# A change to a kernel

A Trainium2 kernel in Tile for eight cores. Each change is traced through the code before it is run; then its result is given, and at the end why.

## The inputs

From the reference program:

~~~python
D_MODEL = 1024
BATCH = 1
SEQ = 512
DEPTH = 2
CHUNK = 64
N_EVEN = (DEPTH + 1) // 2
N_ODD = DEPTH // 2
D_MIX = D_MODEL
D_A = D_MIX // 2
A_HEADS = 8
A_HEAD_DIM = D_A // A_HEADS
A_CONV = 4
LRU_C = 8.0
D_B = D_MIX // 2
B_GROUPS = 8
B_GROUP_DIM = D_B // B_GROUPS
SGU_BLOCK = 128
N_HEADS = 16
HEAD_DIM = D_MODEL // N_HEADS
N_PREV_CHUNKS = 8
BAND = (N_PREV_CHUNKS + 1) * CHUNK
MAX_REL = 256
N_REL = 2 * MAX_REL + 1
D_FF = 2752
FFN_CONV = 3
EPS = 1e-6
NEG_INF = -1e30
kernel_name = "hybrid_rglru_sgu_bandattn_convffn"
~~~

The reference program's inputs, by name, type and shape, before any split over the cores:

~~~text
x: bfloat16 [1, 512, 1024]
norm_ab: bfloat16 [1, 1024]
w_in_ab: bfloat16 [1, 1024, 2048]
lru_conv_w: bfloat16 [1, 4, 512]
lru_conv_b: bfloat16 [1, 512]
lru_gate_r_w: bfloat16 [1, 8, 64, 64]
lru_gate_r_b: bfloat16 [1, 512]
lru_gate_i_w: bfloat16 [1, 8, 64, 64]
lru_gate_i_b: bfloat16 [1, 512]
lru_lambda: bfloat16 [1, 512]
sgu_ln_g: bfloat16 [1, 512]
sgu_ln_b: bfloat16 [1, 512]
sgu_w: bfloat16 [1, 8, 128, 128]
sgu_b: bfloat16 [1, 8, 128]
w_out_ab: bfloat16 [1, 1024, 1024]
norm_attn: bfloat16 [1, 1024]
w_qkv: bfloat16 [1, 1024, 3072]
rel_bias: bfloat16 [1, 16, 513]
w_o: bfloat16 [1, 1024, 1024]
norm_ffn: bfloat16 [2, 1024]
ffn_w_up: bfloat16 [2, 1024, 5504]
ffn_conv_w: bfloat16 [2, 3, 5504]
ffn_conv_b: bfloat16 [2, 5504]
ffn_w_down: bfloat16 [2, 2752, 1024]
norm_final: bfloat16 [1024]
~~~

## The kernel

This version passes the check below. Parts that the changes do not touch are left out, as marked.

~~~python
from concourse import mybir
import concourse.bass as bass
from concourse.masks import make_identity
ALL8 = ("core_a", "core_b", "hbm")
GROUPS = [list(range(8))]
PIECES = [(0, 256), (256, 512)]
T = 512
KT = 8
FF = 344
FFT = [128, 128, 88]
PAD = 4
LRU_C = 8.0
EPS = 1e-6
BF = mybir.dt.bfloat16
F16 = mybir.dt.float16
# ... lines 16 to 42 left out
class K:
    def __init__(self, tc, ins, outs):
        self.tc = tc
        self.nc = tc.nc
        self.ins = {k: v[:] for k, v in ins.items()}
# ... lines 48 to 62 stand in the diff
        nc.scalar.copy(rb[:, PAD + s : PAD + e], psb[:])
    def load(self):
        nc, ins = self.nc, self.ins
        W = self.wpool
        dma = nc.sync.dma_start
        x = ins["x"][0]
        self.xin = W.tile([128, 4, 1024], BF, name="xin")
        self.w_in = W.tile([128, KT, 256], BF, name="w_in")
        self.w_in16 = W.tile([128, KT, 256], F16, name="w_in16")
        self.w_out = W.tile([128, KT, 128], BF, name="w_out")
        self.w_o = W.tile([128, KT, 128], BF, name="w_o")
        self.w_qkv = W.tile([128, KT, 3, 128], BF, name="w_qkv")
        self.w_up = [W.tile([128, KT, 2, FF], BF, name=f"w_up{l}") for l in range(2)]
        self.w_dn = [W.tile([128, 3, KT, 128], BF, name=f"w_dn{l}") for l in range(2)]
        self.xs = W.tile([128, 4, 128], BF, name="xs")
        self.prA = W.tile([8, 128], BF, name="prA")
# ... lines 79 to 84 left out
        self.relraw = W.tile([2, 513], BF, name="relraw")
        self.reltab = W.tile([2, 640], BF, name="reltab")
        self.relr = W.tile([128, 2, 512], BF, name="relr")
        self.relw = W.tile([128, 2, 512], BF, name="relw")
        prA, prB = self.prA, self.prB
        adma = nc.scalar.dma_start
        nc.vector.memset(prA[:], 0.0)
        nc.vector.memset(prB[:], 0.0)
# ... lines 93 to 109 stand in the diff
        g(out=self.gates[64:65, 0, :], in_=ins["lru_gate_r_b"])
        g(out=self.gates[64:65, 1, :], in_=ins["lru_gate_i_b"])
        g(out=self.sguw[:], in_=ins["sgu_w"][0, 0])
        g(out=self.bsrow[:], in_=ins["sgu_b"][0])
        g(out=self.lnb_b[:], in_=ins["sgu_ln_b"].broadcast_to([128, 64]))
        dma(
# ... lines 116 to 118 left out
        dma(out=prB[48:49, :], in_=ins["norm_attn"])
        dma(out=prB[49:51, :], in_=ins["norm_ffn"])
        dma(out=prB[51:52, :], in_=ins["norm_final"].unsqueeze(0))
        wo = ins["w_out_ab"][0]
        dma(out=self.w_out[0:64, :, :], in_=wo[0:512, :].rearrange("(r p) c -> p r c", p=64))
        dma(out=self.w_out[64:128, :, :], in_=wo[512:1024, :].rearrange("(r p) c -> p r c", p=64))
        cw = ins["ffn_conv_w"].rearrange("l k (g c) -> (l k g) c", g=2)
        cb = ins["ffn_conv_b"].rearrange("l (g c) -> (l g) c", g=2)
        for t in range(3):
# ... lines 128 to 166 stand in the diff
        self.ident = W.tile([128, 128], BF, name="ident")
        make_identity(nc, self.ident[:])
        self.ident16 = W.tile([128, 128], F16, name="ident16")
        nc.gpsimd.tensor_copy(self.ident16[:], self.ident[:])
        self.powc = W.tile([128, 1], F32, name="powc")
        nc.gpsimd.memset(self.powc[:, 0:1], -0.5)
        self.tiny = W.tile([64, 1], F32, name="tiny")
        nc.gpsimd.memset(self.tiny[:], 1e-30)
        self.ones = W.tile([128, 128], BF, name="ones")
        nc.gpsimd.memset(self.ones[:], 1.0)
        self.mean1 = W.tile([128, 1], BF, name="mean1")
        nc.gpsimd.memset(self.mean1[:], 1.0 / 1024)
        self.ones_r = W.tile([128, 128], F32R, name="ones_r")
        nc.gpsimd.memset(self.ones_r[:].bitcast(F32), 1.0)
        self.xT = W.tile([128, KT, PAD + T], BF, name="xT")
        nc.gpsimd.memset(self.xT[:, :, 0:PAD], 0.0)
        self.rb = [W.tile([128, PAD + T], F32, name=f"rb{i}") for i in range(2)]
        for b in self.rb:
            nc.gpsimd.memset(b[:, 0:PAD], 0.0)
        self.ac = W.tile([65, T], F16, name="ac")
        nc.gpsimd.memset(self.ac[64:65, :], 1.0)
        for st in range(2):
            nc.gpsimd.memset(self.x_recv[st][0][:, :, 0:1], 0.0)
# ... lines 190 to 207 stand in the diff
        pa = self.pa
        sp = W.tile([64, 8], F32, name="sp")
        lam = pa[0:64, 5:6]
# ... lines 211 to 217 stand in the diff
        nc.vector.tensor_tensor(sp[:, 6:7], sp[:, 4:5], sp[:, 2:3], ALU.add)
# ... lines 219 to 230 stand in the diff
        )
        self.sguC = W.tile([128, 128], F32, name="sguC")
        nc.vector.tensor_copy(self.sguC[64:128, :], psc[64:128, :])
# ... lines 234 to 244 stand in the diff
        nc.vector.tensor_scalar(self.pc[:, 1:48:2], self.pc[:, 1:48:2], 0.5, None, ALU.mult)
    def prep_bias(self):
        nc = self.nc
        flip = self.wpool.tile([128, 128], BF, name="flip")
        nc.gpsimd.memset(flip[:], 0.0)
        nc.gpsimd.affine_select(
            out=flip[:], in_=flip[:], compare_op=ALU.not_equal, fill=1.0, base=-127,
# ... lines 252 to 300 stand in the diff
        n = e - s
        nt = n // 128
        xT = self.xT
        st = {}
        psv = self.ps.tile([128, nt, 64], F32, tag="acc", bufs=2, name="psv")
        for t in range(nt):
            for k in range(KT):
                nc.tensor.matmul(
                    psv[:, t, :],
                    lhsT=xT[:, k, PAD + s + t * 128 : PAD + s + (t + 1) * 128],
                    rhs=self.w_in16[:, k, 192:256],
# ... lines 312 to 324 stand in the diff
                start=k == 0, stop=k == KT - 1,
            )
        self.mx[j] = dict(psv=psv, psz=psz, psg=psg)
    def mixer_v(self, j, rstd):
        nc = self.nc
        s, e = PIECES[j]
        n = e - s
        nt = n // 128
        st = self.mx[j]
        W = self.work
        gv = W.tile([128, nt, 64], F32, tag="gv", name="gv")
        for t in range(nt):
            nc.scalar.activation(gv[:, t, :], st["psv"][:, t, :], AF.Gelu_apprx_tanh, scale=rstd[:, t : t + 1])
# ... lines 338 to 345 stand in the diff
        n = e - s
        st = self.mx[j]
        W = self.work
        rb, pa = self.rb[1], self.pa
# ... lines 350 to 368 stand in the diff
        s, e = PIECES[j]
        n = e - s
# ... lines 371 to 377 stand in the diff
        nc.scalar.activation(th[:], psr[:], AF.Tanh, scale=0.5)
# ... lines 379 to 394 stand in the diff
        nc.vector.scalar_tensor_tensor(ia[:], a[:], 1.0, ix[:], ALU.add, ALU.mult)
        u = W.tile([64, n], F32, tag="lu", bufs=1, name="lu")
        nc.vector.tensor_tensor(u[:], ia[:], sq[:], ALU.mult)
        h = self.hs
        init = 0.0 if s == 0 else h[:, s - 1 : s]
# ... lines 400 to 405 stand in the diff
        n = e - s
        nt = n // 128
        W = self.work
        st = self.mx[j]
        mv = self.small.tile([128, nt, 2], F32, tag="mv", name="mv")
        rv = self.ln_recv[j][:].rearrange("p r (t f) -> p r t f", f=6)
        for t in range(nt):
            nc.vector.bn_aggr(mv[:, t, :], rv[:, :, t, :])
        rstd = self.small.tile([128, nt], F32, tag="lnr", name="lnr")
        nc.vector.tensor_scalar(rstd[:], mv[:, :, 1], EPS, None, ALU.add)
        self.rstd(rstd[:], rstd[:])
        vn = W.tile([128, nt, 64], F16, tag="vn", name="vn")
        for t in range(nt):
# ... lines 419 to 425 stand in the diff
            )
        y = self.ypay[j]
        m = W.tile([128, n], F32, tag="sgm", name="sgm")
        nc.vector.scalar_tensor_tensor(
            m[64:128, :].rearrange("p (t i) -> p t i", i=128),
            psm[64:128, :].rearrange("p (t i) -> p t i", i=128),
            self.pa[64:128, 6:7],
            self.sguC[64:128, :].unsqueeze(1).broadcast_to([64, nt, 128]),
            ALU.mult,
# ... lines 435 to 441 stand in the diff
    def bcast(self, recv, src):
        sem = self.sem()
# ... lines 444 to 450 stand in the diff
        n = e - s
# ... lines 452 to 458 stand in the diff
        n = e - s
        nt = n // 128
        xr = self.xres[:, s:e]
        nc.vector.tensor_tensor(xr, xr, ps[:], ALU.add)
        g = self.pc[:, gcol : gcol + 1]
# ... lines 464 to 470 stand in the diff
                start=True, stop=True,
            )
        if stage < 3:
            nc.vector.tensor_scalar(pay[:, 0 : n // 2].bitcast(BF), xr, g, None, ALU.mult)
# ... lines 475 to 488 stand in the diff
        n = e - s
        nt = n // 128
        recv = self.x_recv[stage][j]
        ss = self.small.tile([128, nt], F32, tag="nss", name="nss")
        nc.vector.tensor_reduce(
            ss[:], recv[:, :, 1 + n // 2 : 1 + n // 2 + nt].rearrange("p r t -> p t r"), AX.X, ALU.add
        )
        rstd = self.small.tile([128, nt], F32, tag="nrs", name="nrs")
        self.rstd(rstd[:], ss[:])
# ... lines 498 to 557 stand in the diff
        n = e - s
        ps = self.ps.tile([128, n], F32, tag="acc", bufs=2, name="psd")
        for t in range(3):
            m = FFT[t]
            recv = self.h_recv[l][j][t]
            for r in range(8):
                nc.tensor.matmul(
# ... lines 565 to 571 stand in the diff
        n = e - s
        rb = self.rb[stage % 2][:, PAD + s : PAD + e]
        xg = self.x_recv[stage][j]
        for i, dst in enumerate((self.qT, self.kT)):
            ps = self.ps.tile([128, n], F32, tag="acc", bufs=2, name="psqk")
            for k in range(KT):
                nc.tensor.matmul(
                    ps[:], lhsT=self.w_qkv[:, k, i, :], rhs=xg[:, k, 1 : 1 + n // 2].bitcast(BF),
# ... lines 580 to 586 stand in the diff
            ps = self.ps.tile([128, 128], F32, tag="acc", bufs=2, name="psv2")
            tt = t - s // 128
            for k in range(KT):
                nc.tensor.matmul(
                    ps[:], lhsT=xg[:, k, 1 + tt * 64 : 1 + (tt + 1) * 64].bitcast(BF), rhs=self.w_qkv[:, k, 2, :],
# ... lines 592 to 640 stand in the diff
        n = e - s
        nt = n // 128
        recv = self.x_recv[3][j]
        rstd = self.norm_stats(j, 3)
        for t in range(nt):
            fo = self.work.tile([128, 8, 128], BF, tag="asb", name="fo")
            nc.vector.tensor_scalar(
                fo[:], recv[:, :, 1 + t * 64 : 1 + (t + 1) * 64].bitcast(BF), rstd[:, t : t + 1], None, ALU.mult
            )
            nc.sync.dma_start(
                out=self.out[0, s + t * 128 : s + (t + 1) * 128, :], in_=fo[:].rearrange("p r c -> p (r c)")
            )
    def build(self):
        tc, nc = self.tc, self.nc
        NP = len(PIECES)
        self.nsem = 0
        self.mx = [None] * NP
# ... lines 658 to 663 left out
        ):
# ... lines 665 to 678 left out
            self.qT = kp.tile([128, T], F16, name="qT")
            self.kT = kp.tile([128, T], F16, name="kT")
            self.vt = kp.tile([128, 4, 128], F16, name="vt")
            self.hs = kp.tile([64, T], F32, name="hs")
            shared = [*self.ln_recv, *self.y_recv]
            shared = [t[:] for t in shared]
            for st in range(2):
                shared += [t[:, :, 1:] for t in self.x_recv[st]]
            for j in range(NP):
# ... lines 688 to 736 stand in the diff
~~~

## The check

Each version is built for the chip and then run in the instruction-level simulator with its race detector on. The run must end, and the outputs must be finite and agree with the reference within bounds. A version can fail by a data race, a semaphore race, a deadlock, NaN or inf, wrong values, a read of memory that it has not written, or a refusal by the build. The simulator fills memory that was never written with NaN and refuses most reads of bytes that still belong to an earlier tile. Tile gives a tile its slot at its first write; tiles of one tag take their slots in the order in which the code first writes them, while other ready work may be reordered; a deadlock over slots is found when the kernel is built. The race detector takes semaphore waits and drains, with what follows from them, as order. Queue order serves between TensorE's matmuls and transposes, except in the row-tile case below; on another engine it does not order a compute instruction's write after an earlier compute instruction's read, whatever the distance. It also counts as data races, when nothing orders them, two engines on one PSUM bank and 32-partition quadrant, reads included; two matmuls from different row tiles of one tiling mode into one bank and quadrant; and two Pool instructions in which different Q7 cores both read or both write the same 16 partitions, the cores being counted from each operand's start partition. A wait on an engine's compute instruction covers its earlier compute instructions. Most reads of SBUF or PSUM bytes last written under another tensor's name are refused, padding included.

## Change 1, to the kernel above

~~~diff
--- before.py
+++ after.py
@@ -48,15 +48,18 @@
         self.out = outs[0]
     def rstd(self, out, ms):
         self.nc.gpsimd.tensor_tensor(out, ms, self.powc[:, 0:1].broadcast_to(list(ms.shape)), ALU.pow)
-    def row_bcast(self, rb, j, rstd):
-        nc = self.nc
-        s, e = PIECES[j]
-        n = e - s
-        nt = n // 128
+    def row_diag(self, j, rstd):
+        nt = (PIECES[j][1] - PIECES[j][0]) // 128
         dg = self.work.tile([128, nt, 128], F32R, tag="dg", name="dg")
-        psb = self.ps.tile([128, n], F32, tag="misc", bufs=3, name="psb")
         for t in range(nt):
-            nc.vector.tensor_scalar(dg[:, t, :], self.ident[:], rstd[:, t : t + 1], None, ALU.mult)
+            self.nc.vector.tensor_scalar(dg[:, t, :], self.ident[:], rstd[:, t : t + 1], None, ALU.mult)
+        return dg
+    def row_bcast(self, rb, j, dg):
+        nc = self.nc
+        s, e = PIECES[j]
+        n = e - s
+        psb = self.ps.tile([128, n], F32, tag="misc", bufs=2, name="psb")
+        for t in range(n // 128):
             nc.tensor.matmul(
                 psb[:, t * 128 : (t + 1) * 128], lhsT=self.ones_r[:], rhs=dg[:, t, :], start=True, stop=True
             )
@@ -93,17 +96,18 @@
         for t in range(4):
             adma(out=self.xin[:, t, :], in_=x[t * 128 : (t + 1) * 128, :])
         dma(out=self.prN[:], in_=ins["norm_ab"][0].rearrange("(k p) -> k p", p=128))
+        dma(out=prA[0:4, 0:64], in_=ins["lru_conv_w"][0])
+        dma(out=prA[4:5, 0:64], in_=ins["lru_conv_b"])
+        dma(out=prA[5:6, 0:64], in_=ins["lru_lambda"])
+        dma(out=prA[6:7, 64:128], in_=ins["sgu_ln_g"])
         pid = nc.sync.partition_id()
+        self.pid = pid
         wi = ins["w_in_ab"][0]
-        for g, src in enumerate((0, 2, 1, 3)):
+        for g, src in ((3, 3), (0, 0), (1, 2), (2, 1)):
             dma(
                 out=self.w_in[:, :, g * 64 : (g + 1) * 64],
                 in_=wi[:, bass.ds(pid * 64 + 512 * src, 64)].rearrange("(t p) c -> p t c", p=128),
             )
-        adma(out=prA[0:4, 0:64], in_=ins["lru_conv_w"][0])
-        adma(out=prA[4:5, 0:64], in_=ins["lru_conv_b"])
-        adma(out=prA[5:6, 0:64], in_=ins["lru_lambda"])
-        adma(out=prA[6:7, 64:128], in_=ins["sgu_ln_g"])
         g = nc.gpsimd.dma_start
         g(out=self.gates[0:64, 0, :], in_=ins["lru_gate_r_w"][0, 0])
         g(out=self.gates[0:64, 1, :], in_=ins["lru_gate_i_w"][0, 0])
@@ -128,39 +132,48 @@
             off = pid * FF + t * 128
             dma(out=prB[t * 12 : t * 12 + 12, 0 : FFT[t]], in_=cw[:, bass.ds(off, FFT[t])])
             dma(out=prB[36 + t * 4 : 40 + t * 4, 0 : FFT[t]], in_=cb[:, bass.ds(off, FFT[t])])
-        def ffn_up(l):
-            for t in range(2):
-                o = 2752 * t
-                dma(
-                    out=self.w_up[l][:, :, t, :],
-                    in_=ins["ffn_w_up"][l, :, bass.ds(pid * FF + o, FF)].rearrange("(t p) c -> p t c", p=128),
-                )
-        def ffn_dn(l):
-            wd = ins["ffn_w_down"][l].rearrange("(r q) c -> q r c", q=FF)
-            for t in range(3):
-                dma(
-                    out=self.w_dn[l][0 : FFT[t], t, :, :],
-                    in_=wd[t * 128 : t * 128 + FFT[t], :, :],
-                )
-        ffn_up(0)
-        dma(out=self.relraw[:], in_=ins["rel_bias"][0])
-        ffn_dn(0)
-        for s in range(3):
-            dma(
-                out=self.w_qkv[:, :, s, :],
-                in_=ins["w_qkv"][0, :, bass.ds(pid * 128 + 1024 * s, 128)].rearrange(
+        self.load_up(0)
+    def gated(self, after, **kw):
+        d = self.nc.sync.dma_start(**kw)
+        if after is not None:
+            self.tc.add_manual_dep(
+                d.ins, after.name,
+                mybir.DependencyInfo(mybir.DependencyClass.Sync, mybir.DependencyReason.DATA),
+                reason="keep bulk loads behind the exchange",
+            )
+    def load_up(self, l, after=None):
+        for g in range(2):
+            self.gated(
+                after,
+                out=self.w_up[l][:, :, g, :],
+                in_=self.ins["ffn_w_up"][l, :, bass.ds(self.pid * FF + 2752 * g, FF)].rearrange(
                     "(t p) c -> p t c", p=128
                 ),
             )
-        nc.vector.tensor_copy(self.reltab[:, 255:639], self.relraw[:, 512:128:-1])
-        nc.vector.tensor_copy(self.reltab[:, 0:255], self.relraw[:, 512:513].broadcast_to([2, 255]))
+    def load_dn(self, l, after=None):
+        wd = self.ins["ffn_w_down"][l].rearrange("(r q) c -> q r c", q=FF)
+        for t in range(3):
+            self.gated(
+                after, out=self.w_dn[l][0 : FFT[t], t, :, :], in_=wd[t * 128 : t * 128 + FFT[t], :, :]
+            )
+    def load_attn(self, after=None):
+        nc, ins = self.nc, self.ins
+        self.gated(after, out=self.relraw[:], in_=ins["rel_bias"][0])
+        nc.gpsimd.tensor_copy(self.reltab[:, 255:639], self.relraw[:, 512:128:-1])
+        nc.gpsimd.tensor_copy(self.reltab[:, 0:255], self.relraw[:, 512:513].broadcast_to([2, 255]))
+        for s in range(3):
+            self.gated(
+                after,
+                out=self.w_qkv[:, :, s, :],
+                in_=ins["w_qkv"][0, :, bass.ds(self.pid * 128 + 1024 * s, 128)].rearrange(
+                    "(t p) c -> p t c", p=128
+                ),
+            )
         scr = nc.dram_tensor("rel_scratch", [2, 640], BF)
-        dma(out=scr[:, 0:639], in_=self.reltab[:, 0:639])
+        self.gated(None, out=scr[:, 0:639], in_=self.reltab[:, 0:639])
         for h in range(2):
-            dma(out=self.relr[:, h, :], in_=bass.AP(scr, h * 640, [[1, 128], [1, 512]]))
-        dma(out=self.w_o[:], in_=ins["w_o"][0].rearrange("(r p) c -> p r c", p=128))
-        ffn_up(1)
-        ffn_dn(1)
+            self.gated(None, out=self.relr[:, h, :], in_=bass.AP(scr, h * 640, [[1, 128], [1, 512]]))
+        self.gated(after, out=self.w_o[:], in_=ins["w_o"][0].rearrange("(r p) c -> p r c", p=128))
     def prep(self):
         nc = self.nc
         W = self.wpool
@@ -190,18 +203,19 @@
     def prep2(self):
         nc = self.nc
         W = self.wpool
-        pst = self.ps.tile([128, 8], BF, tag="misc", bufs=3, name="pstn")
+        pst = self.ps.tile([128, 8], BF, tag="misc", bufs=2, name="pstn")
         nc.tensor.transpose(pst[:], self.prN[:], self.ident[0:8, 0:8])
         self.pn = W.tile([128, 8], F32, name="pn")
         nc.vector.tensor_copy(self.pn[:], pst[:])
-        for k in range(KT):
-            nc.vector.tensor_scalar(
-                self.w_in16[:, k, :], self.w_in[:, k, :], self.pn[:, k : k + 1], None, ALU.mult
-            )
+    def fold(self, c0, c1):
+        self.nc.vector.tensor_tensor(
+            self.w_in16[:, :, c0:c1], self.w_in[:, :, c0:c1],
+            self.pn[:].unsqueeze(2).broadcast_to([128, KT, c1 - c0]), ALU.mult,
+        )
     def prep3(self):
         nc = self.nc
         W = self.wpool
-        pst = self.ps.tile([128, 8], BF, tag="misc", bufs=3, name="pst")
+        pst = self.ps.tile([128, 8], BF, tag="misc", bufs=2, name="pst")
         nc.tensor.transpose(pst[:], self.prA[:], self.ident[0:8, 0:8])
         self.pa = W.tile([128, 8], F32, name="pa")
         nc.vector.tensor_copy(self.pa[:], pst[:])
@@ -211,7 +225,6 @@
         nc.vector.tensor_scalar(sp[:, 0:1], lam, -1.0, None, ALU.mult)
         nc.vector.tensor_tensor(sp[:, 3:4], lam, sp[:, 0:1], ALU.min)
         nc.vector.tensor_scalar(sp[:, 4:5], sp[:, 0:1], 0.0, None, ALU.max)
-        nc.scalar.preload_act_table_set("natural_log_exp_and_others")
         nc.scalar.activation(sp[:, 1:2], sp[:, 3:4], AF.Exp)
         nc.scalar.activation(sp[:, 2:3], sp[:, 1:2], AF.Ln, bias=1.0)
         nc.scalar.preload_act_table_set("gelu_apprx_tanh_and_others")
@@ -219,12 +232,15 @@
         nc.vector.tensor_scalar(sp[:, 5:6], sp[:, 6:7], 0.25 * LRU_C, None, ALU.mult)
         nc.vector.tensor_scalar(sp[:, 7:8], sp[:, 6:7], -0.5 * LRU_C, None, ALU.mult)
         self.sp = sp
-        psw = self.ps.tile([128, 128], BF, tag="misc", bufs=3, name="psw")
+    def prep4(self):
+        nc = self.nc
+        W = self.wpool
+        psw = self.ps.tile([128, 128], BF, tag="misc", bufs=2, name="psw")
         nc.tensor.transpose(psw[:], self.sguw[:], self.ident[:])
         self.swT = W.tile([128, 128], BF, name="swT")
         nc.vector.tensor_copy(self.swT[:], psw[:])
         nc.vector.memset(self.swT[64:128, 0:64], 0.0)
-        psc = self.ps.tile([128, 128], F32, tag="misc", bufs=3, name="psc")
+        psc = self.ps.tile([128, 128], F32, tag="misc", bufs=2, name="psc")
         nc.tensor.matmul(psc[64:128, :], lhsT=self.lnb_b[:], rhs=self.swT[:], start=True, stop=False)
         nc.tensor.matmul(
             psc[64:128, :], lhsT=self.ones[0:1, 0:64], rhs=self.bsrow[:], start=False, stop=True
@@ -234,11 +250,11 @@
     def prep_res(self):
         nc = self.nc
         self.xres = self.wpool.tile([128, T], F32, name="xres")
-        psx = self.ps.tile([128, T], BF, tag="misc", bufs=3, name="psx")
+        psx = self.ps.tile([128, T], BF, tag="misc", bufs=2, name="psx")
         for t in range(4):
             nc.tensor.transpose(psx[:, t * 128 : (t + 1) * 128], self.xs[:, t, :], self.ident[:])
         nc.vector.tensor_copy(self.xres[:], psx[:])
-        pst = self.ps.tile([128, 52], BF, tag="misc", bufs=3, name="pstb")
+        pst = self.ps.tile([128, 52], BF, tag="misc", bufs=2, name="pstb")
         nc.tensor.transpose(pst[:], self.prB[:], self.ident[0:52, 0:52])
         self.pc = self.wpool.tile([128, 52], F32, name="pc")
         nc.vector.tensor_copy(self.pc[:], pst[:])
@@ -252,49 +268,45 @@
             pattern=[[1, 128]], channel_multiplier=1,
         )
         for h in range(2):
-            psf = self.ps.tile([128, 512], F32, tag="misc", bufs=3, name="psf")
+            psf = self.ps.tile([128, 512], F32, tag="misc", bufs=2, name="psf")
             nc.tensor.matmul(psf[:], lhsT=flip[:], rhs=self.relr[:, h, :], start=True, stop=True)
-            nc.vector.tensor_copy(self.relw[:, h, :], psf[:])
-        nc.vector.memset(self.relw[0:64, :, 448:512], -1e30)
-    def first_stats(self, j):
-        nc = self.nc
-        s, e = PIECES[j]
-        t0, t1 = s // 128, e // 128
-        nt = t1 - t0
-        ss = self.small.tile([128, nt], F32, tag="fn_ss", name="ss")
-        rstd = self.small.tile([128, nt], F32, tag="fn_r", name="rstd")
-        for t in range(t0, t1):
-            acc = ss[:, t - t0 : t - t0 + 1]
-            junk = self.work.tile([128, 1024], BF, tag=f"junk{t % 2}", bufs=1, name="junk")
-            if t % 2 == 0:
-                nc.scalar.activation(junk[:], self.xin[:, t, :], AF.Square, scale=1.0 / 32, accum_out=acc)
-            else:
-                nc.vector.tensor_tensor_reduce(
-                    junk[:], self.xin[:, t, :], self.xin[:, t, :], 1.0 / 1024, 0.0, ALU.mult, ALU.add, acc
-                )
-        nc.vector.tensor_scalar(ss[:], ss[:], EPS, None, ALU.add)
-        self.rstd(rstd[:], ss[:])
+            nc.vector.tensor_scalar(self.relw[:, h, :], psf[:], -1.0, None, ALU.mult)
+        nc.vector.memset(self.relw[0:64, :, 448:512], 1e30)
+    def first_sq(self, t, eng):
+        nc = self.nc
+        acc = self.ss0[:, t : t + 1]
+        junk = self.work.tile([128, 1024], BF, tag=f"junk{eng}", bufs=1, name="junk")
+        if eng == "a":
+            nc.scalar.activation(junk[:], self.xin[:, t, :], AF.Square, scale=1.0 / 32, accum_out=acc)
+        else:
+            nc.vector.tensor_tensor_reduce(
+                junk[:], self.xin[:, t, :], self.xin[:, t, :], 1.0 / 1024, 0.0, ALU.mult, ALU.add, acc
+            )
+    def first_rstd(self, j):
+        t0, t1 = PIECES[j][0] // 128, PIECES[j][1] // 128
+        ss = self.ss0[:, t0:t1]
+        rstd = self.small.tile([128, t1 - t0], F32, tag="fn_r", name="rstd")
+        self.nc.vector.tensor_scalar(ss, ss, EPS, None, ALU.add)
+        self.rstd(rstd[:], ss)
         return rstd
-    def first_T(self, j):
+    def first_T(self, j, tag, bufs):
         nc = self.nc
         s, e = PIECES[j]
         n = e - s
         t0, nt = s // 128, n // 128
         kpb = 1024 // n
+        out = []
         for k0 in range(0, KT, kpb):
-            pst = self.ps.tile([128, kpb, n], BF, tag="misc", bufs=3, name="pstx")
-            for k in range(kpb):
-                for t in range(nt):
+            pst = self.ps.tile([128, kpb, n], BF, tag=tag, bufs=bufs, name="pstx")
+            for t in range(nt):
+                for k in range(kpb):
                     nc.tensor.transpose(
                         pst[:, k, t * 128 : (t + 1) * 128],
                         self.xin[:, t0 + t, (k0 + k) * 128 : (k0 + k + 1) * 128],
                         self.ident[:],
                     )
-            dst = self.xT[:, k0 : k0 + kpb, PAD + s : PAD + e]
-            if (k0 // kpb) % 2 == 0:
-                nc.scalar.copy(dst, pst[:])
-            else:
-                nc.vector.tensor_copy(dst, pst[:])
+            out.append((self.xT[:, k0 : k0 + kpb, PAD + s : PAD + e], pst))
+        return out
     def mixer_mm(self, j):
         nc = self.nc
         s, e = PIECES[j]
@@ -312,13 +324,13 @@
                     start=k == 0,
                     stop=k == KT - 1,
                 )
-        psz = self.ps.tile([128, n + 3], F32, tag="up", bufs=3, name="psz")
+        psz = self.ps.tile([128, n + 3], F32, tag="up", bufs=4, name="psz")
         for k in range(KT):
             nc.tensor.matmul(
                 psz[:], lhsT=self.w_in16[:, k, 0:128], rhs=xT[:, k, PAD + s - 3 : PAD + e],
                 start=k == 0, stop=k == KT - 1,
             )
-        psg = self.ps.tile([128, n], F32, tag="up", bufs=3, name="psg")
+        psg = self.ps.tile([128, n], F32, tag="up", bufs=4, name="psg")
         for k in range(KT):
             nc.tensor.matmul(
                 psg[0:64, :], lhsT=self.w_in16[:, k, 128:192], rhs=xT[:, k, PAD + s : PAD + e],
@@ -338,8 +350,9 @@
         lnst = self.keep.tile([128, nt, 6], F32, name=f"lnst{j}")
         for t in range(nt):
             nc.vector.bn_stats(lnst[:, t, :], gv[:, t, :])
-        self.bcast(self.ln_recv[j][:], lnst[:].rearrange("p t f -> p (t f)"))
+        trig = self.bcast(self.ln_recv[j][:], lnst[:].rearrange("p t f -> p (t f)"))
         st["gv"] = gv
+        return trig
     def mixer_conv(self, j):
         nc = self.nc
         s, e = PIECES[j]
@@ -350,19 +363,19 @@
         z = W.tile([128, n + 3], F32, tag="mz", name="mz")
         nc.vector.tensor_tensor(z[:], st["psz"][:], rb[:, PAD + s - 3 : PAD + e], ALU.mult)
         c = W.tile([64, n], F32, tag="cva", bufs=1, name="cva")
-        nc.scalar.activation(c[:], z[0:64, 3 : 3 + n], AF.Identity, bias=pa[0:64, 4:5], scale=pa[0:64, 3:4])
-        zg = W.tile([64, n], F32, tag="mzg", name="mzg")
-        nc.vector.tensor_tensor(zg[:], st["psg"][0:64, :], rb[0:64, PAD + s : PAD + e], ALU.mult)
+        nc.vector.tensor_scalar(c[:], z[0:64, 3 : 3 + n], pa[0:64, 3:4], pa[0:64, 4:5], ALU.mult, ALU.add)
         c2 = W.tile([64, n], F32, tag="cvb", bufs=1, name="cvb")
         nc.vector.scalar_tensor_tensor(c2[:], z[0:64, 2 : 2 + n], pa[0:64, 2:3], c[:], ALU.mult, ALU.add)
         c3 = W.tile([64, n], F32, tag="cvc", bufs=1, name="cvc")
         nc.vector.scalar_tensor_tensor(c3[:], z[0:64, 1 : 1 + n], pa[0:64, 1:2], c2[:], ALU.mult, ALU.add)
         ac = self.ac
         nc.vector.scalar_tensor_tensor(ac[0:64, s:e], z[0:64, 0:n], pa[0:64, 0:1], c3[:], ALU.mult, ALU.add)
+        zg = W.tile([64, n], F32, tag="mzg", name="mzg")
+        nc.vector.tensor_tensor(zg[:], st["psg"][0:64, :], rb[0:64, PAD + s : PAD + e], ALU.mult)
         ga = W.tile([64, n], F32, tag="ga", name="ga")
         gu = W.tile([128, n], F32, tag="gu", name="gu")
+        nc.scalar.activation(gu[64:128, :], z[64:128, 3 : 3 + n], AF.Gelu_apprx_tanh)
         nc.scalar.activation(ga[:], zg[:], AF.Gelu_apprx_tanh)
-        nc.scalar.activation(gu[64:128, :], z[64:128, 3 : 3 + n], AF.Gelu_apprx_tanh)
         st.update(ga=ga, gu=gu)
     def mixer_gates(self, j):
         nc = self.nc
@@ -371,7 +384,7 @@
         st = self.mx[j]
         W = self.work
         sp = self.sp
-        psr = self.ps.tile([64, 2, n], F32, tag="misc", bufs=3, name="psr")
+        psr = self.ps.tile([64, 2, n], F32, tag="misc", bufs=2, name="psr")
         for g in range(2):
             nc.tensor.matmul(psr[:, g, :], lhsT=self.gates[:, g, :], rhs=self.ac[:, s:e], start=True, stop=True)
         th = W.tile([64, 2, n], F32, tag="th", bufs=1, name="th")
@@ -379,16 +392,24 @@
         tt = W.tile([64, n], F32, tag="tt", bufs=1, name="tt")
         nc.scalar.activation(tt[:], th[:, 0, :], AF.Tanh, bias=sp[:, 5:6], scale=sp[:, 5:6])
         nc.scalar.preload_act_table_set("natural_log_exp_and_others")
+        lg = W.tile([64, n], F32, tag="llg", bufs=1, name="llg")
+        nc.scalar.activation(lg[:], tt[:], AF.Ln, bias=self.tiny[:], scale=0.25)
         a = W.tile([64, n], F32, tag="la", bufs=1, name="la")
         nc.scalar.activation(a[:], th[:, 0, :], AF.Exp, bias=sp[:, 7:8], scale=sp[:, 7:8])
-        lg = W.tile([64, n], F32, tag="llg", bufs=1, name="llg")
-        nc.scalar.activation(lg[:], tt[:], AF.Ln, bias=self.tiny[:], scale=0.25)
         sq = W.tile([64, n], F32, tag="lsq", bufs=1, name="lsq")
         nc.scalar.activation(sq[:], lg[:], AF.Exp, scale=0.5)
         if j < len(PIECES) - 1:
             nc.scalar.preload_act_table_set("gelu_apprx_tanh_and_others")
         else:
             nc.scalar.preload_act_table_set("exp_and_others")
+        st.update(th=th, a=a, sq=sq)
+    def mixer_scan(self, j):
+        nc = self.nc
+        s, e = PIECES[j]
+        n = e - s
+        st = self.mx[j]
+        W = self.work
+        th, a, sq = st["th"], st["a"], st["sq"]
         ix = W.tile([64, n], F32, tag="lix", bufs=1, name="lix")
         nc.vector.scalar_tensor_tensor(ix[:], th[:, 1, :], 1.0, self.ac[0:64, s:e], ALU.add, ALU.mult)
         ia = W.tile([64, n], F32, tag="lia", bufs=1, name="lia")
@@ -400,6 +421,7 @@
         nc.vector.tensor_tensor_scan(h[:, s:e], a[:], u[:], init, ALU.mult, ALU.add)
         y = self.ypay[j]
         nc.vector.tensor_tensor(y[0:64, :], h[:, s:e], st["ga"][:], ALU.mult)
+        return self.bcast(self.y_recv[j][:], y)
     def mixer_sgu(self, j):
         nc = self.nc
         s, e = PIECES[j]
@@ -419,7 +441,7 @@
             nc.vector.tensor_scalar(
                 vn[:, t, :], st["gv"][:, t, :], mv[:, t, 0:1], rstd[:, t : t + 1], ALU.subtract, ALU.mult
             )
-        psm = self.ps.tile([128, n], F32, tag="misc", bufs=3, name="psm")
+        psm = self.ps.tile([128, n], F32, tag="misc", bufs=2, name="psm")
         for t in range(nt):
             nc.tensor.matmul(
                 psm[64:128, t * 128 : (t + 1) * 128], lhsT=vn[:, t, :], rhs=self.swT[:], start=True, stop=True
@@ -435,7 +457,6 @@
             ALU.add,
         )
         nc.vector.tensor_tensor(y[64:128, :], m[64:128, :], st["gu"][64:128, :], ALU.mult)
-        self.bcast(self.y_recv[j][:], y)
     def sem(self):
         self.nsem += 1
         return self.cc.sems[self.nsem - 1]
@@ -444,7 +465,9 @@
         self.cc.remote_dma_broadcast_einops(
             recv, src[:], remote_sem=sem, repeat="R p f -> S p R f"
         )
+        trig = self.nc.cur_bb.bb.instructions[-1]
         self.cc.wait_inc(sem, 16, acquire=[recv])
+        return trig
     def proj_out(self, j, recv, w, stage, gcol):
         nc = self.nc
         s, e = PIECES[j]
@@ -452,7 +475,7 @@
         ps = self.ps.tile([128, n], F32, tag="acc", bufs=2, name="pso")
         for r in range(8):
             nc.tensor.matmul(ps[:], lhsT=w[:, r, :], rhs=recv[:, r, :], start=r == 0, stop=r == 7)
-        self.resid(j, ps, stage, gcol)
+        return self.resid(j, ps, stage, gcol)
     def resid(self, j, ps, stage, gcol):
         nc = self.nc
         s, e = PIECES[j]
@@ -464,7 +487,7 @@
         sq = self.work.tile([128, n], BF, tag="sq", name="sq")
         nc.scalar.activation(sq[:], xr, AF.Square)
         pay = self.xpay[stage][j]
-        pss = self.ps.tile([128, nt], F32, tag="misc", bufs=3, name="pss")
+        pss = self.ps.tile([128, nt], F32, tag="misc", bufs=2, name="pss")
         for t in range(nt):
             nc.tensor.matmul(
                 pss[:, t : t + 1], lhsT=sq[:, t * 128 : (t + 1) * 128], rhs=self.mean1[:],
@@ -475,14 +498,14 @@
         else:
             xg = self.work.tile([128, n], BF, tag="xgf", name="xgf")
             nc.vector.tensor_scalar(xg[:], xr, g, None, ALU.mult)
-            pst = self.ps.tile([128, n], BF, tag="misc", bufs=3, name="pstf")
+            pst = self.ps.tile([128, n], BF, tag="misc", bufs=2, name="pstf")
             for t in range(nt):
                 nc.tensor.transpose(
                     pst[:, t * 128 : (t + 1) * 128], xg[:, t * 128 : (t + 1) * 128], self.ident[:]
                 )
             nc.scalar.copy(pay[:, 0 : n // 2].bitcast(BF), pst[:])
         nc.vector.tensor_scalar(pay[:, n // 2 : n // 2 + nt], pss[:], EPS / 8, None, ALU.add)
-        self.bcast(self.x_recv[stage][j][:, :, 1:], pay)
+        return self.bcast(self.x_recv[stage][j][:, :, 1:], pay)
     def norm_stats(self, j, stage):
         nc = self.nc
         s, e = PIECES[j]
@@ -498,60 +521,86 @@
         return rstd
     def norm_in(self, j, stage):
         nc = self.nc
-        s, e = PIECES[j]
         recv = self.x_recv[stage][j]
+        rstd = self.norm_stats(j, stage)
         if j > 0 and stage != 1:
             m = (PIECES[j - 1][1] - PIECES[j - 1][0]) // 2
             nc.vector.tensor_copy(recv[:, :, 0:1], self.x_recv[stage][j - 1][:, :, m : m + 1])
-        rstd = self.norm_stats(j, stage)
-        self.row_bcast(self.rb[stage % 2], j, rstd)
-        return rstd
-    def ffn_up(self, j, l, stage):
+        return rstd, self.row_diag(j, rstd)
+    def ffn_up(self, j, l, stage, dg, mid=None):
         nc = self.nc
         s, e = PIECES[j]
         n = e - s
         rb = self.rb[stage % 2]
         recv = self.x_recv[stage][j]
         W = self.work
-        for t in range(3):
+        groups = [(t, g) for t in range(3) for g in range(2)]
+        st = {}
+        ret = None
+        def col(t, g, i):
             m = FFT[t]
-            res = []
-            for g in range(2):
-                ps = self.ps.tile([128, n + 2], F32, tag="up", bufs=3, name="psup")
-                for k in range(KT):
-                    nc.tensor.matmul(
-                        ps[0:m, :],
-                        lhsT=self.w_up[l][:, k, g, t * 128 : t * 128 + m],
-                        rhs=recv[:, k, 0 : 1 + n // 2].bitcast(BF),
-                        start=k == 0,
-                        stop=k == KT - 1,
-                    )
-                def col(i):
-                    c = t * 12 + (3 * l + i) * 2 + g if i < 3 else 36 + t * 4 + 2 * l + g
-                    return self.pc[0:m, c : c + 1]
-                z = W.tile([128, n + 2], F16, tag="fz", name="fz")
-                nc.vector.tensor_tensor(z[0:m, :], ps[0:m, :], rb[0:m, PAD + s - 2 : PAD + e], ALU.mult)
-                a = W.tile([128, n], F16, tag="fa", name="fa")
-                nc.scalar.activation(
-                    a[0:m, :], z[0:m, 2 : 2 + n], AF.Identity, bias=col(3), scale=col(2)
-                )
-                b = W.tile([128, n], F16, tag="fb", name="fb")
-                nc.scalar.activation(b[0:m, :], z[0:m, 1 : 1 + n], AF.Copy, scale=col(1))
-                c0 = W.tile([128, n], F16, tag="fc0", name="fc0")
-                nc.vector.scalar_tensor_tensor(
-                    c0[0:m, :], z[0:m, 0:n], col(0), a[0:m, :], ALU.mult, ALU.add
-                )
-                c = W.tile([128, n], F16, tag=f"fd{g}", name="fd")
-                nc.vector.tensor_tensor(c[0:m, :], c0[0:m, :], b[0:m, :], ALU.add)
-                res.append(c)
-            gt, ut = res
+            c = t * 12 + (3 * l + i) * 2 + g if i < 3 else 36 + t * 4 + 2 * l + g
+            return self.pc[0:m, c : c + 1]
+        def first(i):
+            t, g = groups[i]
+            m = FFT[t]
+            ps = st.pop(("ps", i))
+            z = W.tile([128, n + 2], F16, tag="fz", bufs=3, name="fz")
+            nc.vector.tensor_tensor(z[0:m, :], ps[0:m, :], rb[0:m, PAD + s - 2 : PAD + e], ALU.mult)
+            a = W.tile([128, n], F16, tag="fa", name="fa")
+            nc.scalar.activation(
+                a[0:m, :], z[0:m, 2 : 2 + n], AF.Identity, bias=col(t, g, 3), scale=col(t, g, 2)
+            )
+            b = W.tile([128, n], F16, tag="fb", name="fb")
+            nc.scalar.activation(b[0:m, :], z[0:m, 1 : 1 + n], AF.Copy, scale=col(t, g, 1))
+            st[i] = (z, a, b)
+        def second(i):
+            t, g = groups[i]
+            m = FFT[t]
+            z, a, b = st.pop(i)
+            c0 = W.tile([128, n], F16, tag="fc0", name="fc0")
+            nc.vector.scalar_tensor_tensor(
+                c0[0:m, :], z[0:m, 0:n], col(t, g, 0), a[0:m, :], ALU.mult, ALU.add
+            )
+            c = W.tile([128, n], F16, tag=f"fd{g}", name="fd")
+            nc.vector.tensor_tensor(c[0:m, :], c0[0:m, :], b[0:m, :], ALU.add)
+            st[("c", i)] = c
+        def third(t):
+            m = FFT[t]
+            gt, ut = st.pop(("c", 2 * t)), st.pop(("c", 2 * t + 1))
             th = W.tile([128, n], F32, tag="fth", name="fth")
             nc.scalar.activation(th[0:m, :], gt[0:m, :], AF.Tanh, scale=0.5)
             sg = W.tile([128, n], F16, tag="fsg", name="fsg")
             nc.vector.scalar_tensor_tensor(sg[0:m, :], th[0:m, :], 1.0, gt[0:m, :], ALU.add, ALU.mult)
             h = self.hpay[l][j][t]
             nc.vector.tensor_tensor(h[:], sg[0:m, :], ut[0:m, :], ALU.mult)
-            self.bcast(self.h_recv[l][j][t][:], h)
+            return self.bcast(self.h_recv[l][j][t][:], h)
+        for i, (t, g) in enumerate(groups):
+            m = FFT[t]
+            ps = self.ps.tile([128, n + 2], F32, tag="up", bufs=4, name="psup")
+            for k in range(KT):
+                nc.tensor.matmul(
+                    ps[0:m, :],
+                    lhsT=self.w_up[l][:, k, g, t * 128 : t * 128 + m],
+                    rhs=recv[:, k, 0 : 1 + n // 2].bitcast(BF),
+                    start=k == 0,
+                    stop=k == KT - 1,
+                )
+            st[("ps", i)] = ps
+            if i == 0:
+                continue
+            if i == 1:
+                self.row_bcast(rb, j, dg)
+                first(0)
+            first(i)
+            second(i - 1)
+            if i % 2 == 0:
+                third(i // 2 - 1)
+            if i == 4 and mid is not None:
+                ret = mid()
+        second(5)
+        self.htrig = third(2)
+        return ret
     def ffn_down(self, j, l, stage, gcol):
         nc = self.nc
         s, e = PIECES[j]
@@ -565,7 +614,7 @@
                     ps[:], lhsT=self.w_dn[l][0:m, t, r, :], rhs=recv[:, r, :],
                     start=(t == 0 and r == 0), stop=(t == 2 and r == 7),
                 )
-        self.resid(j, ps, stage, gcol)
+        return self.resid(j, ps, stage, gcol)
     def qkv(self, j, stage, rstd):
         nc = self.nc
         s, e = PIECES[j]
@@ -580,7 +629,7 @@
                     start=k == 0, stop=k == KT - 1,
                 )
             if i == 0:
-                nc.vector.scalar_tensor_tensor(dst[:, s:e], ps[:], 0.125, rb, ALU.mult, ALU.mult)
+                nc.vector.scalar_tensor_tensor(dst[:, s:e], ps[:], -0.125, rb, ALU.mult, ALU.mult)
             else:
                 nc.vector.tensor_tensor(dst[:, s:e], ps[:], rb, ALU.mult)
         for t in range(s // 128, e // 128):
@@ -592,49 +641,66 @@
                     start=k == 0, stop=k == KT - 1,
                 )
             nc.scalar.activation(self.vt[:, t, :], ps[:], AF.Copy, scale=rstd[:, tt : tt + 1])
+    def attn_scores(self, qt, h):
+        nc = self.nc
+        W = self.work
+        w = (qt + 1) * 128
+        hp = slice(h * 64, (h + 1) * 64)
+        pss = self.ps.tile([128, w], F32, tag="up", bufs=4, name="pssc")
+        nc.tensor.matmul(
+            pss[:], lhsT=self.qT[hp, qt * 128 : (qt + 1) * 128], rhs=self.kT[hp, 0:w],
+            start=True, stop=True,
+        )
+        sb = W.tile([128, 512], F32, tag="asb", name="asb")
+        mx = self.small.tile([128, 4], F32, tag="amx", bufs=4, name="amx")
+        nc.vector.tensor_tensor_reduce(
+            sb[:, 0:w], pss[:], self.relw[:, h, 512 - w : 512], 1.0, 3.0e38, ALU.add, ALU.min, mx[:, 0:1],
+        )
+        p = W.tile([128, 512], F16, tag="ap", name="ap")
+        nc.scalar.activation(
+            p[:, 0:w], sb[:, 0:w], AF.Exp, bias=mx[:, 0:1], scale=-1.0, accum_out=mx[:, 2:3]
+        )
+        return p, mx
+    def attn_pv(self, qt, h, p, mx, pso):
+        nc = self.nc
+        W = self.work
+        w = (qt + 1) * 128
+        hp = slice(h * 64, (h + 1) * 64)
+        nc.vector.reciprocal(mx[:, 3:4], mx[:, 2:3])
+        nc.vector.tensor_scalar(p[:, 0:w], p[:, 0:w], mx[:, 3:4], None, ALU.mult)
+        pst = self.ps.tile([128, 512], F16, tag="misc", bufs=2, name="pstp")
+        for b in range(qt + 1):
+            nc.tensor.transpose(
+                pst[:, b * 128 : (b + 1) * 128], p[:, b * 128 : (b + 1) * 128], self.ident16[:]
+            )
+        pt = W.tile([128, 512], F16, tag="apt", name="apt")
+        if h == 0:
+            nc.scalar.copy(pt[:, 0:w], pst[:, 0:w])
+        else:
+            nc.vector.tensor_copy(pt[:, 0:w], pst[:, 0:w])
+        for b in range(qt + 1):
+            nc.tensor.matmul(
+                pso[hp, :], lhsT=self.vt[:, b, hp], rhs=pt[:, b * 128 : (b + 1) * 128],
+                start=b == 0, stop=b == qt,
+            )
     def attn(self, j):
         nc = self.nc
         s, e = PIECES[j]
-        W = self.work
         o = self.opay[j]
-        for qt in range(s // 128, e // 128):
-            w = (qt + 1) * 128
-            pso = self.ps.tile([128, 128], F32, tag="acc", bufs=2, name="psov")
-            for h in range(2):
-                hp = slice(h * 64, (h + 1) * 64)
-                pss = self.ps.tile([128, w], F32, tag="up", bufs=3, name="pssc")
-                nc.tensor.matmul(
-                    pss[:], lhsT=self.qT[hp, qt * 128 : (qt + 1) * 128], rhs=self.kT[hp, 0:w],
-                    start=True, stop=True,
-                )
-                sb = W.tile([128, 512], F32, tag="asb", name="asb")
-                mx = self.small.tile([128, 4], F32, tag="amx", name="amx")
-                nc.vector.tensor_tensor_reduce(
-                    sb[:, 0:w], pss[:], self.relw[:, h, 512 - w : 512], 1.0, -3.0e38,
-                    ALU.add, ALU.max, mx[:, 0:1],
-                )
-                nc.vector.tensor_scalar(mx[:, 1:2], mx[:, 0:1], -1.0, None, ALU.mult)
-                p = W.tile([128, 512], F16, tag="ap", name="ap")
-                nc.scalar.activation(p[:, 0:w], sb[:, 0:w], AF.Exp, bias=mx[:, 1:2], accum_out=mx[:, 2:3])
-                nc.vector.reciprocal(mx[:, 3:4], mx[:, 2:3])
-                nc.vector.tensor_scalar(p[:, 0:w], p[:, 0:w], mx[:, 3:4], None, ALU.mult)
-                pst = self.ps.tile([128, 512], F16, tag="misc", bufs=3, name="pstp")
-                for b in range(qt + 1):
-                    nc.tensor.transpose(
-                        pst[:, b * 128 : (b + 1) * 128], p[:, b * 128 : (b + 1) * 128], self.ident16[:]
-                    )
-                pt = W.tile([128, 512], F16, tag="apt", name="apt")
-                if h == 0:
-                    nc.scalar.copy(pt[:, 0:w], pst[:, 0:w])
-                else:
-                    nc.vector.tensor_copy(pt[:, 0:w], pst[:, 0:w])
-                for b in range(qt + 1):
-                    nc.tensor.matmul(
-                        pso[hp, :], lhsT=self.vt[:, b, hp], rhs=pt[:, b * 128 : (b + 1) * 128],
-                        start=b == 0, stop=b == qt,
-                    )
-            nc.vector.tensor_copy(o[:, qt * 128 - s : (qt + 1) * 128 - s], pso[:])
-        self.bcast(self.o_recv[j][:], o)
+        units = [(qt, h) for qt in range(s // 128, e // 128) for h in range(2)]
+        nu = len(units)
+        sc = {}
+        sc[0] = self.attn_scores(*units[0])
+        pso = None
+        for i, (qt, h) in enumerate(units):
+            if i + 1 < nu:
+                sc[i + 1] = self.attn_scores(*units[i + 1])
+            if h == 0:
+                pso = self.ps.tile([128, 128], F32, tag="acc", bufs=2, name="psov")
+            self.attn_pv(qt, h, *sc.pop(i), pso)
+            if h == 1:
+                nc.vector.tensor_copy(o[:, qt * 128 - s : (qt + 1) * 128 - s], pso[:])
+        return self.bcast(self.o_recv[j][:], o)
     def final(self, j):
         nc = self.nc
         s, e = PIECES[j]
@@ -688,49 +754,79 @@
                 shared += [t[:] for t in hr[j]]
             nsem = (1 + 1 + 4 + 6 + 1) * NP
             with tc.collective(replica_groups=GROUPS, shared_outs=shared, sems=nsem) as self.cc:
-                P = range(NP)
-                self.prep()
-                self.load()
-                with tc.manual_schedule(engines={mybir.EngineType.Activation}):
-                    self.prep2()
-                    r0 = self.first_stats(0)
-                    self.first_T(0)
-                    self.prep3()
-                    r1 = self.first_stats(1)
-                    self.first_T(1)
-                    self.row_bcast(self.rb[1], 0, r0)
-                    self.mixer_mm(0)
-                    self.row_bcast(self.rb[1], 1, r1)
-                    self.mixer_v(0, r0)
-                    self.mixer_conv(0)
-                    self.mixer_mm(1)
-                    self.mixer_v(1, r1)
-                    self.mixer_gates(0)
-                    self.mixer_sgu(0)
-                    self.mixer_conv(1)
-                    self.mixer_gates(1)
-                    self.mixer_sgu(1)
-                self.prep_res()
-                for j in P:
-                    self.proj_out(j, self.y_recv[j], self.w_out, 0, 49)
-                for j in P:
-                    self.norm_in(j, 0)
-                    self.ffn_up(j, 0, 0)
-                for j in P:
-                    self.ffn_down(j, 0, 1, 48)
-                self.prep_bias()
-                for j in P:
-                    rstd = self.norm_in(j, 1)
-                    self.qkv(j, 1, rstd)
-                    self.attn(j)
-                for j in P:
-                    self.proj_out(j, self.o_recv[j], self.w_o, 2, 50)
-                for j in P:
-                    self.norm_in(j, 2)
-                    self.ffn_up(j, 1, 2)
-                for j in P:
-                    self.ffn_down(j, 1, 3, 51)
-                for j in P:
-                    self.final(j)
+                E = mybir.EngineType
+                with tc.manual_schedule(engines={E.PE, E.Activation, E.DVE, E.Pool}):
+                    self.body()
+    def body(self):
+        nc = self.nc
+        self.ss0 = self.wpool.tile([128, 4], F32, name="ss0")
+        nc.scalar.preload_act_table_set("natural_log_exp_and_others")
+        self.load()
+        self.prep()
+        self.prep2()
+        TA = self.first_T(0, "misc", 2)
+        self.first_sq(0, "a")
+        self.first_sq(1, "v")
+        self.prep3()
+        r0 = self.first_rstd(0)
+        nc.vector.tensor_copy(*[v[:] for v in TA[0]])
+        nc.vector.tensor_copy(*[v[:] for v in TA[1]])
+        self.first_sq(2, "a")
+        self.first_sq(3, "a")
+        TB = self.first_T(1, "up", 4)
+        dg0 = self.row_diag(0, r0)
+        self.row_bcast(self.rb[1], 0, dg0)
+        self.fold(192, 256)
+        self.fold(0, 64)
+        self.fold(64, 128)
+        r1 = self.first_rstd(1)
+        self.fold(128, 192)
+        nc.scalar.copy(*[v[:] for v in TB[0]])
+        nc.vector.tensor_copy(*[v[:] for v in TB[1]])
+        self.mixer_mm(0)
+        lt0 = self.mixer_v(0, r0)
+        dg1 = self.row_diag(1, r1)
+        self.row_bcast(self.rb[1], 1, dg1)
+        self.mixer_conv(0)
+        self.mixer_mm(1)
+        lt1 = self.mixer_v(1, r1)
+        self.prep4()
+        self.mixer_gates(0)
+        self.mixer_sgu(0)
+        self.load_dn(0, lt1)
+        self.mixer_conv(1)
+        self.mixer_scan(0)
+        self.mixer_gates(1)
+        self.mixer_sgu(1)
+        self.mixer_scan(1)
+        self.prep_res()
+        self.proj_out(0, self.y_recv[0], self.w_out, 0, 49)
+        t = self.proj_out(1, self.y_recv[1], self.w_out, 0, 49)
+        self.load_attn(t)
+        t = self.ffn(0, 0, 48)
+        self.load_dn(1, t)
+        self.prep_bias()
+        P = range(len(PIECES))
+        nrm = self.norm_in(0, 1)
+        for j in P:
+            rstd, dg = nrm
+            self.row_bcast(self.rb[1], j, dg)
+            self.qkv(j, 1, rstd)
+            self.attn(j)
+            if j == 0:
+                nrm = self.norm_in(1, 1)
+        for j in P:
+            self.proj_out(j, self.o_recv[j], self.w_o, 2, 50)
+        self.ffn(1, 2, 51)
+        for j in P:
+            self.final(j)
+    def ffn(self, l, stage, gcol):
+        _, dg0 = self.norm_in(0, stage)
+        _, dg1 = self.ffn_up(0, l, stage, dg0, lambda: self.norm_in(1, stage))
+        if l == 0:
+            self.load_up(1, self.htrig)
+        self.ffn_up(1, l, stage, dg1)
+        self.ffn_down(0, l, stage + 1, gcol)
+        return self.ffn_down(1, l, stage + 1, gcol)
 def kernel(tc, ins, outs):
     K(tc, ins, outs).build()
~~~

### Trace

1. Hunks in diff order.
- `row_bcast` splits into `row_diag` (DVE, tag `dg`) and `row_bcast` (PE); `psb` goes from `misc` bufs 3 to 2.
- `load`: prA rows move to the Sync queue, the w_in column order changes, and bulk loads become `gated`, `load_up`, `load_dn`, `load_attn`.
- `prep2`, `fold`, `prep3`, `prep4`: the fold becomes one broadcast `tensor_tensor` per column range; `misc` is 2 everywhere.
- `prep_bias`: relw is negated, mask 1e30. `first_sq` and `first_rstd` use the shared `ss0`; `first_T(j, tag, bufs)` returns its PSUM tiles uncopied.
- `up` bufs 3 to 4. `mixer_gates` is cut, with `mixer_scan` split off; `bcast` returns a trigger.
- `ffn_up` is pipelined; `attn` is split with the sign of the scores flipped.
- `build`: `manual_schedule` now covers PE, Activation, DVE and Pool; `body` gives a new order.

2. PSUM banks. Before: acc 2, misc 3, up 3. After: acc 2, misc 2, up 4. The sum is 8 banks both times, which the Trainium skill's PSUM page gives as the whole memory. A `pstx` tile is [128, 4, 256] in BF, 4 * 256 * 2 = 2048 bytes, one bank. Space holds. What changes is how many `misc` tiles may be live: two.

3. Does any stretch of `body` need three live `misc` tiles? The opening runs as follows.
- `self.prep2()`: `pstn` is tile 1 of `misc`. PE transposes prN; DVE runs `nc.vector.tensor_copy(self.pn[:], pst[:])`, its last reader. Tile 1 frees early.
- `TA = self.first_T(0, "misc", 2)`: s=0, e=256, n=256, kpb = 1024 // 256 = 4, so `range(0, 8, 4)` makes k0 = 0 and 4: two tiles, 2 and 3 of `misc`. PE writes 8 transposes into each. No reader is emitted here; the function only runs `out.append((self.xT[...], pst))`.
- After these, both `misc` slots hold TA[0] and TA[1], once pstn has left its slot.
- `first_sq(0, "a")` and `first_sq(1, "v")` take no PSUM.
- `self.prep3()`: `pst = self.ps.tile([128, 8], BF, tag="misc", bufs=2, name="pst")` is tile 4. Its first write is `nc.tensor.transpose(pst[:], self.prA[:], ...)` on PE.

4. Who frees a slot for tile 4? Only the last readers of TA[0] or TA[1], which are `nc.vector.tensor_copy(*[v[:] for v in TA[0]])` and the same for `TA[1]`. Both stand after `self.prep3()` and `r0 = self.first_rstd(0)` in `body`.

5. Can DVE reach those copies? Its order in the code is: pn copy, `tensor_tensor_reduce` of `first_sq(1, "v")`, then from prep3 `nc.vector.tensor_copy(self.pa[:], pst[:])`, the `sp` arithmetic, the `ss` add of `first_rstd(0)`, and only then the TA copies. The pa copy reads tile 4, so it needs the prA transpose, which needs a slot, which needs a TA copy standing behind the pa copy in the same DVE order.

6. Could DVE be reordered to break this? In the old build only Activation stood inside `manual_schedule`, so DVE and PE could move ready work. Now `engines={E.PE, E.Activation, E.DVE, E.Pool}` names DVE, and `self.body()` is called inside it, so DVE keeps the written order. The TA copies cannot overtake. Even the PE side does not help, since the prA transpose is the one stuck.
The cycle is: prA transpose waits on release of a TA tile; the release waits on the TA copy; the TA copy waits on the pa copy by DVE order; the pa copy waits on the prA transpose. It is closed on every schedule that honours the written DVE order, and depends on no data.

7. Is the count of tiles really two live at that point, not one? TA[0] covers `xT[:, 0:4, ...]` and TA[1] `xT[:, 4:8, ...]`; both are returned and both are read later. With the old three `misc` slots the prA tile would have had one. With two it has none. The cut from 3 to 2 and the late copies meet here.

8. Second batch: `TB = self.first_T(1, "up", 4)` takes two of four `up` slots. `mixer_mm(0)` then takes psz and psg, filling four, with TB copied before it in Activation and DVE order. No cycle there.

9. Does `row_diag` followed by `row_bcast` hold? `dg0` is written on DVE, then read by PE into `psb`; the ScalarE copy at the end of `row_bcast` frees it. The TA copies precede, so slots would be free at that point.

10. Liveness of gate tiles: `th`, `la`, `lsq` have bufs=1 and are now read in `mixer_scan`. The order is gates(0), sgu(0), conv(1), scan(0), gates(1): the readers of piece 0 come before the writers of piece 1. Closed by `self.mixer_scan(0)` before `self.mixer_gates(1)`.

11. Does the sign flip in attention keep values? qT is scaled by -0.125 and relw by -1.0, so sb holds -(score); `ALU.min` with 3.0e38 gives minus the maximum; Exp with `scale=-1.0, bias=mx[:, 0:1]` gives exp(score - max). The masked +1e30 becomes exp of a large negative, zero. Values agree.

12. `ffn_up` by hand: i=0 only matmuls; i=1 runs row_bcast, first(0), first(1), second(0); i=2 first(2), second(1), third(0); i=4 ends with `ret = mid()`; after the loop second(5) and third(2). At i=1 two psup tiles are live in four `up` slots. `fz` has 3, with two live. The mid call returns `(rstd, dg)`, which `_, dg1 =` unpacks. No cycle.

13. Gated loads: `load_attn(t)` puts reltab copies on Pool, waiting for relraw, whose DMA waits on a trigger traced earlier. The trigger depends on nothing behind those Pool copies. `self.pid` is set in `load` before `load_up(0)`. Operands: Pool's tensor_copy works on SBUF only, so the rule against Pool in PSUM is kept. The `tensor_tensor` in `fold` has SBUF inputs both starting at partition 0.

14. Weighing. Nothing else traced fails, and the slot cycle of steps 3 to 6 comes in the first few instructions of the body. Tile looks for slots when the kernel is built, so the forecast is that the build reports a deadlock at the `misc` tile `pst` of `prep3`, before any simulation. The remaining doubt is whether `manual_schedule` truly fixes DVE order, as its definition is not printed.

Verdict before the run: it deadlocks (chance of passing: 6 in 100).

### Result

The version deadlocked.

~~~text
concourse.bass_interp.DeadlockException: Deadlock detected!
Tile pst_271 (needed by I-272, InstMatmult from kernel.py::219) is waiting for a slot of tag 'misc' of pool 'ps' (bufs=2); all of that tag's slots are held by pstx_249, pstx_258.
If the tiles on a line above must be live at the same time, raise bufs= for their tag or give some of them another tag.
Core 0, ins I-274, InstTensorCopy from kernel.py::221 deadlocked waiting for instruction I-272, InstMatmult from kernel.py::219 to complete in instruction I-274
Core 0, ins I-276, InstTensorScalarPtr from kernel.py::225 deadlocked waiting for instruction I-274, InstTensorCopy from kernel.py::221 to complete in instruction I-276
Core 0, ins I-277, InstTensorTensor from kernel.py::226 deadlocked waiting for instruction I-274, InstTensorCopy from kernel.py::221 to complete in instruction I-277
Core 0, ins I-277, InstTensorTensor from kernel.py::226 deadlocked waiting for instruction I-276, InstTensorScalarPtr from kernel.py::225 to complete in instruction I-277
Core 0, ins I-278, InstTensorScalarPtr from kernel.py::227 deadlocked waiting for instruction I-276, InstTensorScalarPtr from kernel.py::225 to complete in instruction I-278
Core 0, ins I-278, InstTensorScalarPtr from kernel.py::227 deadlocked waiting for instruction I-277, InstTensorTensor from kernel.py::226 to start in instruction I-278
Core 0, ins I-279, InstActivation from kernel.py::228 deadlocked waiting for instruction I-277, InstTensorTensor from kernel.py::226 to complete in instruction I-279
Core 0, ins I-280, InstActivation from kernel.py::229 deadlocked waiting for instruction I-279, InstActivation from kernel.py::228 to complete in instruction I-280
Core 0, ins I-281, InstLoadActFuncSet from kernel.py::230 deadlocked waiting for instruction I-280, InstActivation from kernel.py::229 to start in instruction I-281
Core 0, ins I-282, InstTensorTensor from kernels/tile_own_2444ea4d635
~~~

## Trying a fix

Steps 3 to 6 found this fault: pstx_249 and pstx_258 are the TA tiles holding both misc slots, and I-272 needs pst_271. I-274 is the pa copy ahead of their readers. The cut message shows no other tag. A repair must put both TA copies before prep3.

~~~diff
--- before.py
+++ after.py
@@ -768,8 +768,8 @@
         self.first_sq(0, "a")
         self.first_sq(1, "v")
+        nc.vector.tensor_copy(*[v[:] for v in TA[0]])
+        nc.vector.tensor_copy(*[v[:] for v in TA[1]])
         self.prep3()
         r0 = self.first_rstd(0)
-        nc.vector.tensor_copy(*[v[:] for v in TA[0]])
-        nc.vector.tensor_copy(*[v[:] for v in TA[1]])
         self.first_sq(2, "a")
         self.first_sq(3, "a")
~~~

Both TA copies need only xin transposes already issued, so DVE reaches them and frees two misc slots without waiting for pst of prep3. No tile or byte is added; misc stays at 2 and PSUM at 8 banks. Later misc tiles each have a reader before a third is needed, and TB leaves two up slots for psz and psg. The remaining risk is a fault hidden behind the opening, likely in left-out pool counts or the trigger dependencies. Chance of passing: 82 in 100.

The patched version passed the check.

The run confirms that two `misc` slots suffice once the TA copies precede `prep3`; the patched version was not run on a chip. The patch cures the fault for the check and gives up issuing the `pa` work and `first_rstd(0)` ahead of those copies. "A repair must put both TA copies before prep3" is too strong: one copy there frees the slot needed. By the code, calling `prep3` before `first_T(0, "misc", 2)` would serve too; neither was run.

## Why change 1 failed

The rule is in the description of the check and in the message: a `misc` tile takes its slot at its first write, and waits there while both slots are held by tiles whose readers have not run. Here those readers stood behind the waiter's own reader in a fixed DVE order.

In the passing kernel `first_T` copied each tile itself, ahead of `prep3`, with three slots and DVE outside `manual_schedule`.

On a chip. The build stops while the instructions are being ordered, so no program exists and nothing reaches a chip.

The trace in hindsight. The trace reached the real cause, and steps 3 to 6 decided it.

Step 14 left open whether `manual_schedule` fixes DVE order, since its definition is not printed, so step 6 rested on the engine list. I-278 waiting for I-277 "to start", though it needs no data from it, supports that order for this stretch. The link from the TA copies back to the `self.pa` copy is read from the order in `body`. The other checks, such as the attention signs and the `ffn_up` pipeline, are not reached by the failing build; the patched version, which keeps those lines, passed.

To carry over. When a helper stops copying its PSUM tiles out and returns them instead, list every later tile of the same tag up to the moved copies. Where they need more slots than `bufs`, see whether the copy that frees a slot waits for the tile that needs it, through data or through an order that `manual_schedule` fixes.
